# A change to a kernel

A Trainium2 kernel in raw Bass. Each change is traced through the code before it is run; then its result is given, and at the end why.

## The inputs

From the reference program:

~~~python
D_MODEL = 1024
BATCH = 1
SEQ = 1024
DEPTH = 2
DEC_BATCH = 8
DEC_SEQ = 4
PAST_LEN = 8192
PAGE_SIZE = 128
N_EVEN = (DEPTH + 1) // 2
N_ODD = DEPTH // 2
GLA_HEADS = 4
GLA_V_WIDTH = D_MODEL // 2
GLA_DV = GLA_V_WIDTH // GLA_HEADS
GLA_DK = GLA_DV // 2
GLA_K_WIDTH = GLA_HEADS * GLA_DK
GLA_RANK = 16
GLA_TAU = 16.0
GLA_CHUNK = 16
S5_WIDTH = D_MODEL - GLA_V_WIDTH
S5_GROUP = 16
S5_GROUPS = S5_WIDTH // S5_GROUP
S5_STATE = 64
LRU_WIDTH = D_MODEL
LRU_BLOCKS = 8
LRU_BLOCK = LRU_WIDTH // LRU_BLOCKS
LRU_C = 8.0
CONV_WIDTH = 4
D_FF = 4 * D_MODEL
NORM_EPS = 1e-6
EVEN_IN_WIDTH = 2 * GLA_K_WIDTH + 2 * GLA_V_WIDTH + GLA_RANK + S5_WIDTH
kernel_name = 'hybrid_gla_s5_rglru_step'
~~~

The reference program's inputs, by name, type and shape:

~~~text
x_prompt: float32 [1, 1024, 1024]
x_sample: float32 [8, 4, 1024]
state_gla: float32 [1, 8, 4, 64, 128]
state_s5_re: float32 [1, 8, 32, 64]
state_s5_im: float32 [1, 8, 32, 64]
state_lru: float32 [1, 8, 1024]
state_conv: float32 [1, 8, 3, 1024]
norm_mix_even: float32 [1, 1024]
w_in_even: float32 [1, 1024, 2064]
gla_w_a2: float32 [1, 16, 256]
gla_b_a2: float32 [1, 256]
gla_norm: float32 [1, 512]
s5_a_re: float32 [1, 32, 64]
s5_a_im: float32 [1, 32, 64]
s5_log_dt: float32 [1, 32]
s5_b_re: float32 [1, 32, 64, 16]
s5_b_im: float32 [1, 32, 64, 16]
s5_c_re: float32 [1, 32, 16, 64]
s5_c_im: float32 [1, 32, 16, 64]
s5_d: float32 [1, 32, 16]
s5_w_glu: float32 [1, 512, 512]
s5_b_glu: float32 [1, 512]
w_out_even: float32 [1, 1024, 1024]
norm_mix_odd: float32 [1, 1024]
w_in_odd: float32 [1, 1024, 2048]
conv_w: float32 [1, 4, 1024]
conv_b: float32 [1, 1024]
lru_w_r: float32 [1, 8, 128, 128]
lru_b_r: float32 [1, 1024]
lru_w_i: float32 [1, 8, 128, 128]
lru_b_i: float32 [1, 1024]
lru_lam: float32 [1, 1024]
w_out_odd: float32 [1, 1024, 1024]
norm_mlp: float32 [2, 1024]
w_up: float32 [2, 1024, 4096]
w_down: float32 [2, 4096, 1024]
norm_final: float32 [1024]
~~~

## The kernel

This version passes the check below. Parts that the changes do not touch are left out, as marked.

~~~python
from contextlib import ExitStack
import concourse.bass as bass
from concourse import mybir
F32 = mybir.dt.float32
F32R = mybir.dt.float32r
ALU = mybir.AluOpType
ACT = mybir.ActivationFunctionType
P = 128
D = 1024
KT = D // P
SEQ = 1024
NB, NS = 8, 4
T = SEQ + NB * NS
CH = 352
NCH = T // CH
FT = 4 * D // P
# ... lines 17 to 49 left out
        self.var, self.per, self.first = var, per, self.n
# ... lines 51 to 55 left out
HG = FT // 2
# ... lines 57 to 75 left out
ACC = index(["u0", "u1", "u2", "norm0", "u3", "q0", "g0", "q1", "k0", "g1", "k1", "g2", "g3", "alr",
             "lg0", "v0", "lg1", "v2", "v1", "glu0", "glu1", "glu2", "glu3",
             "head0", "head1", "head2", "head3"] + [f"oute{m}" for m in range(KT)]
            + _odd + [f"outo{m}" for m in range(KT)])
S5R = index(["ab0t", "ab0r", "cd0a", "cd0b", "ab1t", "ab1r", "cd1a", "cd1b", "ef0a", "ef0b", "ab2t", "ab2r",
             "cd2a", "cd2b", "ef1a", "ef1b", "ab3t", "ab3r", "cd3a", "cd3b", "ef2a", "ef2b", "ef3a", "ef3b"])
XW = CH
UNIT = 512
RING, SPARE, NRING = (3, 0, 1), 2, 6
F0, F1 = 1, 0
UP_MARKS, DOWN_MARKS = 11, KT
X_PARTS = 36
STEP_MARKS, STEP_EVS, STEP_UNITS = UP_MARKS + DOWN_MARKS, 6 + KT, 12
AFTER = {"u0": 2, "u1": 3, "u2": 5, "u3": 6, "u4": 7, "u5": 8, "u6": 9, "u7": 11,
         "d0": 13, "d1": 15, "d2": 17, "d3": 19}
LAST_MARK = UP_MARKS + STEP_MARKS * (HG - 1)
LAST_EV = 6 + STEP_EVS * (HG - 1)
# ... lines 93 to 103 stand in the diff
    SPLIT[_name] = _at
    _at += _n
SSQ_N = KT - 1
# ... lines 107 to 114 left out
GC = 128
NGC = SEQ // GC
BL = 16
NBL = GC // BL
# ... lines 119 to 122 left out
def trunk_kernel(nc, x_t, w_stream, w_mlp, par_d, par5_d, cst_d, w_a2, w_ri, st_gla, odd_lru, odd_conv,
# ... lines 124 to 130 left out
    with ExitStack() as ctx:
        def sem(name):
            return ctx.enter_context(nc.semaphore(name))
# ... lines 134 to 154 left out
        TT = sb(ctx, "TT", [P, 4, T])
# ... lines 156 to 202 left out
                S = sb(gla, "S", [P, 2, P])
# ... lines 204 to 206 left out
        X = sb(ctx, "X", [P, KT, T])
# ... lines 208 to 260 left out
        sq_done, ssq_add, first_add = sem("sq_done"), sem("ssq_add"), sem("first_add")
# ... lines 262 to 269 left out
        snap, u_sum = sem("snap"), sem("u_sum")
        raw_in = [[sem("raw_in00"), sem("raw_in01")], [sem("raw_in10"), sem("raw_in11")]]
        u_hi, u_ready = [sem("u_hi0"), sem("u_hi1")], [sem("u_ready0"), sem("u_ready1")]
        xs_temp, xs_hi, xs_ready = sem("xs_temp"), sem("xs_hi"), sem("xs_ready")
# ... lines 274 to 311 left out
        def read_wait(eng, name):
            t = ACC[name]
            eng.wait_ge(acc_read[t % 2], t // 2 + 1)
        def s5_done_wait(eng, name):
            eng.wait_ge(s5_done, S5R[name] + 1)
        def s5_read_wait(eng, name):
# ... lines 318 to 323 stand in the diff
        def late(n):
            return (WH[:, SPARE, 0:XW], WH[:, SPARE, XW:2 * XW], TR[:, 0, :], XZ[:, 4, :],
                    WL[:, SPARE, 0:XW], WL[:, SPARE, XW:2 * XW], TR[:, 1, :], TR[:, 2, :])[n]
        def xs(layer, name, i, part):
            if name == "b11":
                return early(4 * part + i)
            if name == "t1":
# ... lines 331 to 337 stand in the diff
            n = 3 * i + ("c3", "c2", "c4").index(name)
            return HB[:, 4 * (n // 6):4 * (n // 6) + 2, :].rearrange("p a b -> p (a b)")[:, n % 6 * XW:(n % 6 + 1) * XW]
        def ring(w, u):
            at = u % NRING % 2 * UNIT
            return w[:, RING[u % NRING // 2], at:at + UNIT]
# ... lines 343 to 345 left out
        B_CHAIN, B_P24 = ms[:, 0, 0:XW], ms[:, 1, 0:XW]
        B_P3, B_F0, B_F1 = acc[:, 1, 0, 0:XW], acc[:, 1, 1, 0:XW], acc[:, 0, 0, 0:XW]
        B_NORM = (acc[:, 0, 1, :], acc[:, 0, 2, :], acc[:, 1, 2, :])
        SN = [TT[:, 2, n * XW:(n + 1) * XW] for n in range(3)]
# ... lines 350 to 371 left out
        def _(sp):
# ... lines 373 to 433 left out
            read_wait(sp, "lg1")
# ... lines 435 to 470 left out
            for i, k in enumerate(ORDER):
# ... lines 472 to 476 left out
                sp.dma_start(X[:, k, :], xz_scr[k]).then_inc(x_in[k], 16)
# ... lines 478 to 480 left out
            def load_mlp(layer):
                def load(slot, n, units):
                    sp.wait_ge(u_ready[layer], units)
# ... lines 484 to 496 left out
                load(F0, 4 * HG - 4, u + 6)
                load(F1, 4 * HG - 3, u + 8)
                load(F0, 4 * HG - 2, u + 12)
                load(F1, 4 * HG - 1, u + 12)
            load_mlp(0)
            sp.wait_ge(u_ready[0], LAST_UNIT + 4)
# ... lines 503 to 507 left out
            for c in range(NCH):
                for k in range(0, KT, 2):
                    sp.wait_ge(y_ready, c * KT + k + 2)
                    sp.dma_start(y_t.rearrange("k p t -> p k t")[:, k:k + 2, cols_of(c)], X[:, k:k + 2, cols_of(c)])\
# ... lines 512 to 515 left out
        def _(pool):
            for n in range(POOL_LOADS):
                if n == STREAM["eo1"]:
                    done_wait(pool, "glu3")
                    pool.memset(QM[1][:, :], 0.0).then_inc(qm_zero, 1)
                if n >= RAW:
# ... lines 522 to 544 stand in the diff
            weight_sums(0)
            weight_sums(1)
            for m in range(1, KT):
# ... lines 548 to 553 left out
        def _(pe):
# ... lines 555 to 560 left out
            def product(t, slots, cols, ops, nk=KT, xn=None, ks=None, free=False, beside=None, passes=PASSES):
                ks = ks or range(nk)
                for at, k in enumerate(ks):
                    if xn is not None:
                        pe.wait_ge(xl_done, xn + at + 1)
                    s, col = slots(k), cols(k)
                    for c in range(NCH):
                        for i, (w, x) in enumerate(passes):
# ... lines 569 to 593 left out
            def norm_sum(r):
                pe.wait_ge(ssq_add, SSQ_N * r)
# ... lines 596 to 680 left out
            def cd_ef(q):
                def part(k):
# ... lines 683 to 694 left out
            def values(tiles, beside=None):
                n = STREAM["v0"]
                for j in tiles:
# ... lines 698 to 700 left out
                    for b in range(3):
# ... lines 702 to 706 left out
                        at = (3 * j + b) * GC
# ... lines 708 to 756 left out
            def gla_front(it):
# ... lines 758 to 767 left out
                for i in range(NBL):
                    at, keys = (c * NBL + i) * 2 * BL, (i + 1) * BL
# ... lines 770 to 817 left out
            def sample_outputs(p):
# ... lines 819 to 822 left out
                for e in range(2):
                    h, at = 2 * p + e, p * 64 + e * 32
# ... lines 825 to 844 left out
            for it in range(2 * NGC):
# ... lines 846 to 849 left out
                else:
                    read_wait(pe, "glu3")
# ... lines 852 to 865 left out
            for h in range(4):
                t = ACC[f"head{h}"]
                pe.wait_ge(sq_done, KT + h + 1)
# ... lines 869 to 876 left out
            def first_outputs():
                n, t = STREAM["eo0"], ACC["oute0"]
                split_wait(pe, n)
                for pair in ((0, 1), (2, 3)):
                    for j in range(2):
                        if pair[0] == 0:
                            claim(t + j)
                        for k in pair:
                            if j == 0:
                                pe.wait_ge(xl_done, SPLIT["o"] + k + 1)
                            for c in range(NCH):
                                for i, (w, x) in enumerate(PASSES):
# ... lines 889 to 891 left out
                        if pair[1] == 3:
                            last.then_inc(acc_done[(t + j) % 2], 1)
            first_outputs()
            for j in range(2, KT):
                n, t, last = STREAM["eo0"] + j // 2, ACC[f"oute{j}"], j == KT - 1
# ... lines 897 to 900 left out
            def norm_row(r):
                pe.wait_ge(ssq_add, SSQ_N * r)
                for b, (_, lo, hi) in zip(B_NORM, NSUM):
                    pe.matmul(b[:, 0:hi - lo], ones[:, :], TT[:, 3, lo:hi], start=True, stop=True).then_inc(sum_done, 1)
            def mlp(layer, r):
# ... lines 906 to 912 stand in the diff
                                             stop=stop and i == 3 and j == 2, skip_group_check=chain)
                    last.then_inc(mark[layer], 1)
                def up(u0, units, evs, snaps, first=False):
                    def ready(j):
                        pe.wait_ge(u_ready[layer], units + (j + 1))
                    ready(0)
                    if not first:
                        pe.wait_ge(evict[layer], evs - 1)
                    segment(B_CHAIN, u0, "b11", True, False, True, wait=first)
                    if first:
                        read_wait(pe, "oute6" if layer == 0 else "outo6")
                        read_wait(pe, "oute7" if layer == 0 else "outo7")
                    segment(B_F0, u0, "p1", True, False, wait=first)
                    ready(1)
                    pe.wait_ge(snap, 3 * HG * layer + snaps + 1)
                    segment(B_CHAIN, u0 + 1, "t1", False, False, True, wait=first)
                    if first:
                        norm_row(r)
                    ready(2)
                    segment(B_P24, u0 + 2, "b21", True, True, wait=first)
                    segment(B_F0, u0 + 2, "p2", False, True, wait=first)
                    ready(3)
                    pe.wait_ge(snap, 3 * HG * layer + snaps + 2)
                    segment(B_CHAIN, u0 + 3, "t2", False, False, True, wait=first)
                    ready(4)
                    segment(B_P3, u0 + 4, "b22", True, True, wait=first)
                    ready(5)
                    pe.wait_ge(snap, 3 * HG * layer + snaps + 3)
                    segment(B_CHAIN, u0 + 5, "t3", False, True, True, wait=first)
# ... lines 942 to 947 left out
                    segment(B_P24, u0 + 7, "n4", True, True, wait=first)
                    segment(B_F1, u0 + 7, "p2", False, True)
                def down_weight(w, u0, m, k):
                    at = (1 - k) * 2 * P + m % 2 * P
                    return ring(w, u0 + m // 2)[:, at:at + P]
                def down(u0, units, evs, hiddens):
                    pe.wait_ge(h_ready, FT * layer + hiddens)
                    for m in range(KT):
                        if m % 2 == 0:
                            pe.wait_ge(u_ready[layer], units + (m // 2 + 1))
# ... lines 958 to 964 left out
                def first_sum():
                    pe.wait_ge(fin_add, SSQ_N)
# ... lines 967 to 974 left out
                def last_down(u0):
                    pe.wait_ge(u_ready[layer], LAST_UNIT + 4)
# ... lines 977 to 1001 left out
                with pe.Fori(0, HG - 1) as i:
                    units, evs = i * STEP_UNITS + 8, i * STEP_EVS + 6
# ... lines 1004 to 1037 left out
            project(f"gate{KT - 1}", f"gate{KT - 1}", free=True)
            project_pair(("outo0", "outo1"), ("outo0", "outo1"), SPLIT["mix"])
            for m in range(2, KT):
# ... lines 1041 to 1048 stand in the diff
                act.wait_ge(x_in[k], 16)
                act.activation(XH[:, k, :], X0[:, k, :], ACT.Identity, scale=p_col(G_NORM[0], k)).then_inc(xh_done, 1)
            def first_square(k):
                act.wait_ge(xl_done, SPLIT["norm0"] + k + 1)
                act.activation(X0[:, k, :], X0[:, k, :], ACT.Square).then_inc(sq_done, 1)
            def first_root():
# ... lines 1055 to 1061 left out
                read_wait(act, "norm0")
# ... lines 1063 to 1066 left out
            def hi(n, loads=0):
# ... lines 1068 to 1071 left out
                act.activation(WH[:, n % SLOTS, :], WR[:, n % RAW, :], ACT.Copy).then_inc(w_hi, 1)
# ... lines 1073 to 1079 left out
            def square(r, i, k):
                if i >= 4:
                    act.wait_ge(ssq_add, SSQ_N * (r - 1) + i - 3)
                act.activation(TT[:, (i - 1) % 3 if i else 3, :], X[:, k, :], ACT.Square).then_inc(sq_done, 1)
            def unit_hi(layer, u, source):
# ... lines 1085 to 1087 left out
                act.activation(out, source, ACT.Copy).then_inc(u_hi[layer], 1)
            def up_hi(layer, j, u, free, raws, sums):
                if free is not None:
                    act.wait_ge(mark[layer], free)
                if j in (0, 2):
                    act.wait_ge(raw_in[layer][F0], raws)
                elif j in (6, 7):
                    act.wait_ge(raw_in[layer][F1], raws)
                else:
                    act.wait_ge(u_sum, 4 * HG * layer + sums + {1: 1, 3: 2, 4: 3, 5: 4}[j])
                unit_hi(layer, u, up_source(j))
            def down_hi(layer, j, u, free, raws):
                act.wait_ge(mark[layer], free)
                for f in (F0, F1):
                    act.wait_ge(raw_in[layer][f], raws)
                unit_hi(layer, u, down_source(j))
            def x_split(r):
                layer = r // 2
                order = X_ORDER[layer]
                def free_row(n):
                    q = n // 3
                    if layer == 0 and q < 4:
                        return
                    if q == KT - 1:
                        done_wait(act, "oute7" if layer == 0 else "outo7")
# ... lines 1113 to 1139 stand in the diff
                act.wait_ge(mark[layer], after)
                act.activation(SN[n], B_CHAIN, ACT.Copy).then_inc(snap, 1)
# ... lines 1142 to 1148 stand in the diff
                else:
                    act.wait_ge(xl_done, SPLIT["mix"] + KT)
# ... lines 1151 to 1157 stand in the diff
                    if j in ((1, 3, 5) if layer == 0 else (4, 5, 6)):
# ... lines 1159 to 1174 stand in the diff
                    act.activation(RS[:, lo:up], b[:, 0:up - lo], ACT.Ln, bias=few[:, 0:1], scale=1.0 / D).then_inc(sum_read, 1)
                act.wait_ge(sum_read, 3 * r)
                act.activation(RS[:, :], RS[:, :], ACT.Exp, scale=-0.5).then_inc(rs_ready, 1)
                for i in range(4):
                    act.activation(xs(layer, "n4", i, 0), x_temp("c4", i), ACT.Copy).then_inc(xs_hi, 1)
            def residual(r):
                def x_hi(i, k):
                    act.activation(XH[:, k, :], X[:, k, :], ACT.Identity, scale=p_col(G_NORM[r], k)).then_inc(xh_done, 1)
# ... lines 1183 to 1194 left out
                for i, (b, lo, up) in enumerate(NSUM):
                    act.wait_ge(sum_done, 3 * (r - 1) + i + 1)
                    act.activation(RS[:, lo:up], ms[:, b, 0:up - lo], ACT.Ln, bias=few[:, 0:1], scale=1.0 / D)\
# ... lines 1198 to 1200 left out
            def last_norm():
# ... lines 1202 to 1208 left out
                for c in range(NCH):
                    for m in range(KT):
                        act.wait_ge(fin_read, c * KT + m + 1)
                        if m >= 4:
                            if c:
                                act.wait_ge(fin_used, (c - 1) * SSQ_N + m - 3)
# ... lines 1215 to 1217 left out
                        act.activation(TT[:, row, cols_of(c)], X[:, m, cols_of(c)], ACT.Square).then_inc(fin_sq, 1)
# ... lines 1219 to 1221 left out
            def read_ab(q):
                s5_done_wait(act, f"ab{q}t")
                act.activation(WIN[:, :, :, :].rearrange("p r g n -> p r (g n)"), ms[:, :, :], ACT.Copy).then_inc(s5_read, 1)
# ... lines 1225 to 1227 left out
                act.activation(T7[:, :].rearrange("p (c g) -> p g c", g=GQ), ms[:, 0, 0:P].rearrange("p (g c) -> p g c", g=GQ), ACT.Copy).then_inc(s5_read, 1)
# ... lines 1229 to 1235 left out
            def read_cd_back(q):
                flat = VV(q).rearrange("p r q n -> p (r q n)")
                s5_done_wait(act, f"cd{q}b")
                act.activation(flat[:, 6 * YW:8 * YW], ms[:, 0, 0:2 * YW], ACT.Copy).then_inc(s5_read, 1)
# ... lines 1240 to 1242 left out
            def read_ef(q, halves=(0, 1)):
                for half in halves:
# ... lines 1245 to 1247 left out
                    act.activation(G[:, 4 * half * YW:4 * (half + 1) * YW].rearrange("p (j e n) -> p e j n", e=2, n=YW),
                                   ms[:, :, 0:2 * YW].rearrange("p e (j n) -> p e j n", n=YW), ACT.Copy).then_inc(s5_read, 1)
            def read_u(q):
# ... lines 1251 to 1254 left out
                act.activation(cut(RAW_U[q]), bank(t), ACT.Copy).then_inc(acc_read[t % 2], 1)
# ... lines 1256 to 1281 left out
            def silu(h):
                read_wait(act, f"g{h}")
# ... lines 1284 to 1291 left out
            act.activation(WH[:, 0, 0:512], WR[:, 0, 0:512], ACT.Copy).then_inc(w_part, 1)
            act.activation(WH[:, 0, 512:1024], WR[:, 0, 512:1024], ACT.Copy).then_inc(w_hi, 1)
# ... lines 1294 to 1375 left out
            act.activation(WAH[0:LR, :], wa2[0:LR, :], ACT.Copy).then_inc(wa_hi, 1)
            read_wait(act, "alr")
            act.activation(ALH[0:LR, :], ALR[:, :], ACT.Copy).then_inc(al_hi, 1)
# ... lines 1379 to 1399 left out
            def z_hi(k):
                act.activation(XH[:, k, :], ZS[k], ACT.Copy).then_inc(xh_done, 1)
# ... lines 1402 to 1410 left out
            def read_kt(it):
# ... lines 1412 to 1414 left out
                act.activation(KTR[:, it % 2, :], ms[:, 0, 0:P], ACT.Copy).then_inc(kt_ready, 1)
            for m in range(4):
# ... lines 1417 to 1421 left out
                read_wait(act, f"glu{m}")
                act.activation(XH[:, 4 + m, :], ZS[m], ACT.Copy).then_inc(xh_done, 1)
                if m < 2:
                    hi(20 + m)
            def head_square(h):
                if h >= 2:
                    act.wait_ge(gg_done, h - 1)
                act.activation(TT[:, h % 2, :], (Q, K)[h % 2][:, h // 2, :], ACT.Square).then_inc(sq_done, 1)
            for it in range(2 * NGC):
# ... lines 1431 to 1435 left out
                act.activation(K[:, p, c * GC:(c + 1) * GC], glb[:, GLB[2 + b], GC:2 * GC], ACT.Copy).then_inc(o_read, 1)
# ... lines 1437 to 1448 left out
            act.activation(K[:, :, SEQ:T], four[:, :, 1, :], ACT.Copy).then_inc(so_read, 1)
# ... lines 1450 to 1454 left out
            def head_hi(h):
                act.wait_ge(gg_done, h + 1)
                act.activation(XH[:, h, :], (Q, K)[h % 2][:, h // 2, :], ACT.Copy).then_inc(xh_done, 1)
            for first in (0, 2):
# ... lines 1459 to 1463 left out
                for h in (first, first + 1):
                    read_wait(act, f"head{h}")
# ... lines 1466 to 1474 left out
            def mlp(layer):
                def squared(u, tiles):
                    act.wait_ge(t_ready, FT * layer + tiles)
                    act.activation(TT[:, u, :], TT[:, u, :], ACT.Square).then_inc(h_sq, 1)
                def rounded(u, tiles, free):
                    act.wait_ge(mark[layer], free)
                    act.wait_ge(h_sq, FT * layer + tiles)
                    act.activation(HH[:, u, :], TT[:, u, :], ACT.Copy).then_inc(h_hi, 1)
                def step(i, last=False):
# ... lines 1484 to 1486 left out
                    snapshot(layer, 0, m + 1, e)
                    up_hi(layer, 5, 13, m, None, i * 4 + 4)
                    up_hi(layer, 6, 14, m + AFTER["u0"], i * 32 + 32, None)
                    snapshot(layer, 1, m + 3)
                    up_hi(layer, 7, 15, m + AFTER["u1"], i * 32 + 32, None)
                    snapshot(layer, 2, m + 6)
# ... lines 1493 to 1495 left out
                    squared(0, i * 2 + 3)
                    down_hi(layer, 3, 19, m + AFTER["u5"], i * 32 + 48)
                    def following(j, after):
                        if not last:
                            up_hi(layer, j, 20 + j, m + AFTER[after], i * 32 + 64, i * 4 + 8)
# ... lines 1501 to 1508 stand in the diff
                snapshot(layer, 2, 6)
                up_hi(layer, 0, 8, AFTER["u2"], 32, None)
# ... lines 1511 to 1519 stand in the diff
                for u in range(2):
                    rounded(u, FT - 1 + u, LAST_MARK)
                if layer == 0:
# ... lines 1523 to 1538 left out
            def decays_of(n):
# ... lines 1540 to 1544 left out
                read_wait(act, f"r{n}")
# ... lines 1546 to 1555 left out
            def gelu_gate(m):
                read_wait(act, f"gate{m}")
                act.activation(TT[:, 0, :], TT[:, 0, :], ACT.Gelu_apprx_tanh).then_inc(gelu_done, 1)
            def mix_hi(k):
                act.wait_ge(hb_ready, k + 1)
                act.activation(XH[:, k, :], HB[:, k, :], ACT.Copy).then_inc(xh_done, 1)
            for n in range(2):
                read_wait(act, f"xb{n}")
                hi(STREAM[f"xb{n}"] + SLOTS)
            act.wait_ge(lam_dve, 2)
            for n in range(KT - 1):
# ... lines 1567 to 1573 left out
                if n < KT - 2:
                    read_wait(act, f"xb{n + 2}")
# ... lines 1576 to 1586 left out
            read_wait(act, f"r{n}")
# ... lines 1588 to 1606 left out
        def _(dve):
            step = Chain(dve, dve_step)
            link = step.link
            def tt(out, a, b, op):
                return dve.tensor_tensor(out, a, b, op)
            def stt(out, a, scalar, b, op0, op1):
                return dve.scalar_tensor_tensor(out=out, in0=a, scalar=scalar, in1=b, op0=op0, op1=op1)
            def lo_part(dst, src, hi, want):
                dve.wait_ge(xh_done, want)
                tt(dst, src, hi.bitcast(F32), ALU.subtract).then_inc(xl_done, 1)
# ... lines 1617 to 1620 left out
            def first_sum(k):
                dve.wait_ge(sq_done, k + 1)
# ... lines 1623 to 1625 left out
            def scale_u(q):
                read_wait(dve, f"u{q}")
# ... lines 1628 to 1630 left out
                def part(dst, lo, hi, l):
# ... lines 1632 to 1635 left out
                part(UR[:, L - NS:L, NB + NC:CW], SEQ, T, NS).then_inc(ur_done, 1)
# ... lines 1637 to 1772 left out
            def build_angles(q):
# ... lines 1774 to 1777 left out
                t, rest = tn
                count = over(c_("count").unsqueeze(1), shape)
# ... lines 1780 to 2063 left out
            def head_gate(h):
                o = (Q, K)[h % 2][:, h // 2, :]
                dve.wait_ge(g_in[h % 2], 16 * (h // 2 + 1))
                dve.wait_ge(sq_done, KT + h + 1)
# ... lines 2068 to 2094 left out
            def add_to_residual(m, t, per5=0, before=None):
                dve.wait_ge(acc_done[t % 2], per5 + (t // 2 + 1))
                if before is not None:
                    dve.wait_ge(acc_read[t % 2], before)
                tt(cut(X[:, m, :]), cut(X[:, m, :]), bank(t), ALU.add).then_inc(acc_read[t % 2], 1)
            def sum_square(r, k):
                dve.wait_ge(sq_done, sq_base(r) + k + 1)
                if k > 1:
                    dve.wait_ge(ssq_add, SSQ_N * (r - 1) + k - 1)
                tt(TT[:, 3, :], TT[:, 3, :], TT[:, (k - 1) % 3, :], ALU.add).then_inc(ssq_add, 1)
            def unit_lo(layer, u, count, source):
                dve.wait_ge(u_hi[layer], count)
# ... lines 2107 to 2109 left out
                tt(out, source, high, ALU.subtract).then_inc(u_ready[layer], 1)
            def up_lo(layer, j, u, units):
                unit_lo(layer, u, units, up_source(j))
            def x_rests(r):
# ... lines 2114 to 2120 stand in the diff
                    else:
                        ins = stt(out, source, gain, high, ALU.mult, ALU.subtract)
                    ins.then_inc(xs_ready, 1)
                def x(i, c):
# ... lines 2125 to 2155 stand in the diff
                for j in range(KT):
                    name = f"oute{j}" if layer == 0 else f"outo{j}"
                    if layer == 0:
                        dve.wait_ge(x_in[order[j]], 32)
# ... lines 2160 to 2169 stand in the diff
                    if j in ((1, 3, 5) if layer == 0 else (4, 5, 6)):
# ... lines 2171 to 2182 stand in the diff
                    stt(XL[:, i, :], X[:, i, :], p_col(G_NORM[r], i), XH[:, i, :].bitcast(F32), ALU.mult, ALU.subtract)\
                        .then_inc(xl_done, 1)
                dve.wait_ge(evict[0], LAST_EV)
                for m in range(KT):
                    dve.wait_ge(mark[0], LAST_MARK + m + 1)
                    tt(cut(X[:, m, :]), cut(X[:, m, :]), down_bank(m), ALU.add).then_inc(evict[0], 1)
# ... lines 2189 to 2199 left out
            def mlp(layer):
                s0, s1, s2 = SN
                t0, t1 = TT[:, 0, :], TT[:, 1, :]
                chunk = [slice(c * XW, (c + 1) * XW) for c in range(3)]
# ... lines 2204 to 2206 left out
                def c11(m, e, n):
                    dve.wait_ge(snap, 3 * HG * layer + n + 1)
# ... lines 2209 to 2213 left out
                def c12(m, e, n):
                    dve.wait_ge(snap, 3 * HG * layer + n + 3)
                    dve.wait_ge(mark[layer], m + 7)
                    tt(t0[:, chunk[1]], s2, B_P3, ALU.add).then_inc(evict[layer], 1)
                    dve.wait_ge(evict[layer], e + 3)
                    relu(t0[:, 0:2 * XW], t0[:, 0:2 * XW], slice(0, 2 * XW)).then_inc(t_ready, 1)
                def p5(n):
                    dve.wait_ge(snap, 3 * HG * layer + n + 2)
                    link(tt(s1, s1, s0, ALU.subtract))
                def c22(m):
                    dve.wait_ge(mark[layer], m + 8)
                    tt(t1[:, chunk[0]], B_CHAIN, s1, ALU.subtract)
                    relu(t1[:, chunk[1]], B_CHAIN, chunk[1]).then_inc(evict[layer], 1)
                def c21(m, e):
                    dve.wait_ge(mark[layer], m + 10)
                    dve.wait_ge(evict[layer], e + 4)
                    tt(t1[:, chunk[0]], t1[:, chunk[0]], B_P24, ALU.add).then_inc(evict[layer], 1)
                def f1(m, e):
                    dve.wait_ge(mark[layer], m + 11)
                    relu(t1[:, chunk[2]], B_F1, chunk[2]).then_inc(evict[layer], 1)
                    dve.wait_ge(evict[layer], e + 6)
                    relu(t1[:, chunk[0]], t1[:, chunk[0]], chunk[0]).then_inc(t_ready, 1)
                def hidden_lo(u, count):
                    dve.wait_ge(h_hi, FT * layer + count)
                    tt(HL[:, u, :], TT[:, u, :], HH[:, u, :].bitcast(F32), ALU.subtract).then_inc(h_ready, 1)
                def turn(i, last=False):
# ... lines 2240 to 2249 left out
                    unit_lo(layer, 17, u + 10, down_source(1))
                    c12(m, e, n)
                    unit_lo(layer, 18, u + 11, down_source(2))
# ... lines 2253 to 2258 stand in the diff
                        elif j < 4:
                            unit_lo(layer, 20 + j, u + (13 + j), down_source(j))
# ... lines 2261 to 2274 stand in the diff
                    add(5)
                    following(4)
                    add(6)
                    add(7)
                up_lo(layer, 6, 6, 7)
                up_lo(layer, 7, 7, 8)
                dve.wait_ge(ssq_add, SSQ_N * r)
                c11(0, 0, 0)
# ... lines 2283 to 2299 stand in the diff
                step.end(HG - 2)
                turn(HG - 2, True)
                for x in range(2):
# ... lines 2303 to 2305 left out
            def last_norm():
                def scale(c, k):
                    row = X[:, k, cols_of(c)]
                    stt(row, row, p_col("g_final", k), RS[:, cols_of(c)], ALU.mult, ALU.mult).then_inc(y_ready, 1)
                dve.wait_ge(evict[1], LAST_EV)
                for c in range(NCH):
                    for m in range(KT):
# ... lines 2313 to 2315 left out
                        tt(X[:, m, cols_of(c)], X[:, m, cols_of(c)], acc[:, 1 - b // 3, b % 3, 0:CH], ALU.add)\
# ... lines 2317 to 2324 left out
            def lam():
                link(dve.tensor_scalar(spt[:, :], par[:, PAR["lam"][0]:PAR["lam"][1]], 0.0, None, ALU.min))
                stt(spt[:, :], spt[:, :], 2.0, par[:, PAR["lam"][0]:PAR["lam"][1]], ALU.mult, ALU.subtract).then_inc(lam_dve, 1)
# ... lines 2328 to 2338 left out
            def take_xb(n):
# ... lines 2340 to 2348 left out
                read_wait(dve, f"xb{n}")
# ... lines 2350 to 2364 left out
            def recur(n):
                dve.wait_ge(gates_done, 3 * n + 3)
                link(stt(TT[:, 3, :], TT[:, 2, :], 1.0, TT[:, 3, :], ALU.add, ALU.mult))
                read_wait(dve, f"i{n}")
# ... lines 2369 to 2516 left out
~~~

## The check

Each version is built for the chip and then run in the instruction-level simulator with its race detector on. The run must end, and the outputs must be finite and agree with the reference within bounds. A version can fail by a data race, a semaphore race, a deadlock, NaN or inf, wrong values, a read of memory that it has not written, or a refusal by the build. The simulator fills memory that was never written with NaN and refuses most reads of bytes that still belong to an earlier tile.

## Change 1, to the kernel above

~~~diff
--- before.py
+++ after.py
@@ -93,11 +93,14 @@
 LAST_UNIT = 8 + STEP_UNITS * (HG - 1)
 X_ORDER = (ORDER, tuple(range(KT)))
 X_ROWS = ((4, 5, 6, 7, 2, 3, 0, 1), tuple(range(KT)))
-X_COUNT = {"b11": lambda i: 2 * i + 1, "t1": lambda i: 2 * i + 2, "p1": lambda i: 9 + i,
-           "b21": lambda i: 13 + 5 * i, "p2": lambda i: 14 + 5 * i, "t2": lambda i: 15 + 5 * i,
-           "b22": lambda i: 16 + 5 * i, "t3": lambda i: 17 + 5 * i, "n4": lambda i: 33 + i}
-X_SLOT = {"p1": lambda i: i, "b21": lambda i: 4 + 5 * i, "p2": lambda i: 5 + 5 * i, "t2": lambda i: 6 + 5 * i,
-          "b22": lambda i: 7 + 5 * i, "t3": lambda i: 8 + 5 * i}
+PARTS_LATE = [(name, 3) for name in ("b21", "p2")] + [("t2", 2), ("t2", 3)] \
+    + [(name, i) for name in ("b22", "t3", "n4") for i in range(4)]
+PARTS = ([(name, i) for i in range(4) for name in ("b11", "p1", "t1")]
+         + [(name, i) for i in range(3) for name in ("b21", "p2")] + [("t2", 0), ("t2", 1)] + PARTS_LATE,
+         [(name, i) for i in range(4) for name in ("b11", "t1")] + [("p1", i) for i in range(4)]
+         + [(name, i) for i in range(3) for name in ("b21", "p2")] + [("t2", 0), ("t2", 1)] + PARTS_LATE)
+X_COUNT = tuple({part: n + 1 for n, part in enumerate(parts)} for parts in PARTS)
+X_SLOT = {part: n for n, part in enumerate(p for p in PARTS[1] if p[0] not in ("b11", "t1", "n4"))}
 SPLIT = {}
 _at = 0
 for _name, _n in (("norm0", KT), ("z", 4), ("zg", 4), ("o", 4), ("norm2", KT), ("mix", 8)):
@@ -318,6 +321,8 @@
             eng.wait_ge(s5_read, S5R[name] + 1)
         def split_wait(eng, n, per=0):
             eng.wait_ge(w_ready, per + (n + 1))
+        def sq_base(r):
+            return KT + 4 + KT * (r - 1)
         def early(n):
             return (HH, HL)[n // 6][:, 2:4, :].rearrange("p a b -> p (a b)")[:, n % 6 * XW:(n % 6 + 1) * XW] \
                 if n < 12 else XZ[:, n - 12, :]
@@ -331,7 +336,7 @@
                 return early(8 + 4 * part + i)
             if name == "n4":
                 return late(4 * part + i)
-            n = X_SLOT[name](i)
+            n = X_SLOT[name, i]
             row = X_ROWS[layer][n // 3]
             return (XH, XL)[part][:, row, n % 3 * XW:(n % 3 + 1) * XW]
         def x_temp(name, i):
@@ -522,23 +527,50 @@
                     split_wait(pool, n - RAW)
                 pool.dma_start(WR[:, n % RAW, :], w_stream[n]).then_inc(w_first[n % RAW], 16)
             def weight_sums(layer):
-                def sums(units, earlier, raws, count):
+                def s1(raws):
                     pool.wait_ge(raw_in[layer][F1], raws)
-                    if earlier is not None:
-                        pool.wait_ge(u_ready[layer], earlier)
                     pool.tensor_tensor(W_SUM, W_A21, W_A22, ALU.add).then_inc(u_sum, 1)
+                def s2(units):
                     pool.wait_ge(u_ready[layer], units + 2)
                     pool.tensor_tensor(W_SUM, W_SUM, W_A11, ALU.subtract).then_inc(u_sum, 1)
+                def s4(units):
                     pool.wait_ge(u_ready[layer], units + 4)
                     pool.tensor_tensor(W_SUM, W_A12, W_SUM, ALU.subtract).then_inc(u_sum, 1)
+                def s3(count):
                     pool.wait_ge(u_sum, count)
                     pool.tensor_tensor(W_A11, W_A11, W_A21, ALU.subtract).then_inc(u_sum, 1)
+                def sums(units, earlier, raws, count):
+                    pool.wait_ge(u_ready[layer], earlier)
+                    s1(raws)
+                    s2(units)
+                    s4(units)
+                    s3(count)
+                def first(r):
+                    at = (1, 3, 5) if layer == 0 else (4, 5, 6)
+                    for j in range(KT - 1):
+                        if j < 4:
+                            k = X_ORDER[layer][j]
+                            read_wait(pool, f"oute{j}" if layer == 0 else f"outo{j}")
+                            pool.tensor_tensor(x_temp("c3", j), X[:, k, XW:2 * XW], X[:, k, 0:XW], ALU.subtract)\
+                                .then_inc(xs_temp, 1)
+                        if j == at[0]:
+                            s1(16)
+                        if j == at[1]:
+                            s2(0)
+                        if j == at[2]:
+                            s4(0)
+                            s3(4 * HG * layer + 3)
+                        if 0 < j <= (4 if layer == 0 else 6):
+                            pool.wait_ge(sq_done, sq_base(r) + j + 1)
+                            if j > 1:
+                                pool.wait_ge(ssq_add, SSQ_N * (r - 1) + j - 1)
+                            pool.tensor_tensor(TT[:, 3, :], TT[:, 3, :], TT[:, (j - 1) % 3, :], ALU.add).then_inc(ssq_add, 1)
                 if layer == 0:
                     pool.wait_ge(smk_ready, 2)
                     pool.wait_ge(sm_done, 1)
                 else:
                     pool.wait_ge(u_ready[0], LAST_UNIT + 4)
-                sums(0, None, 16, 4 * HG * layer + 3)
+                first(2 * layer + 1)
                 sums(8, 8, 32, 4 * HG * layer + 7)
                 with pool.Fori(0, HG - 2) as i:
                     sums(i * STEP_UNITS + 20, i * STEP_UNITS + 20, i * 32 + 64, i * 4 + (4 * HG * layer + 11))
@@ -906,7 +938,7 @@
                 def segment(out, unit, name, start, stop, chain=False, wait=False):
                     for i in range(4):
                         if wait:
-                            pe.wait_ge(xs_ready, X_PARTS * layer + X_COUNT[name](i))
+                            pe.wait_ge(xs_ready, X_PARTS * layer + X_COUNT[layer][name, i])
                         hi, lo = (xs(layer, name, i, part) for part in range(2))
                         for j, (w, x) in enumerate(((WH, hi), (WH, lo), (WL, hi))):
                             last = pe.matmul(out, ring(w, unit)[:, i * P:(i + 1) * P], x, start=start and i == 0 and j == 0,
@@ -1041,8 +1073,6 @@
                 project(f"outo{m}", f"outo{m}", free=(m == KT - 1))
             mlp(1, 3)
         G_NORM = ["g_mix_even", "g_mlp0", "g_mix_odd", "g_mlp1", "g_final"]
-        def sq_base(r):
-            return KT + 4 + KT * (r - 1)
         @block.scalar
         def _(act):
             def first_hi(k):
@@ -1113,27 +1143,29 @@
                     else:
                         act.wait_ge(x_free, q - 3 if layer == 0 else 3 + KT - 1 + q + 1)
                 def plain(name, i, k, c):
-                    if name in X_SLOT:
-                        free_row(X_SLOT[name](i))
+                    if name != "b11":
+                        free_row(X_SLOT[name, i])
                     act.activation(xs(layer, name, i, 0), X[:, k, c * XW:(c + 1) * XW], ACT.Identity, scale=p_col(G_NORM[r], k))\
                        .then_inc(xs_hi, 1)
-                def front(i):
+                def b11(i):
                     plain("b11", i, order[i], 0)
+                def t1(i):
                     act.wait_ge(xs_temp, KT * layer + i + 1)
                     act.activation(xs(layer, "t1", i, 0), x_temp("c3", i), ACT.Identity, scale=p_col(G_NORM[r], order[i]))\
                        .then_inc(xs_hi, 1)
-                def rest(i):
+                def p1(i):
                     plain("p1", i, order[i], 2)
-                def pair(i):
+                def outer(i):
                     plain("b21", i, order[i + 4], 0)
                     plain("p2", i, order[i + 4], 2)
+                def sum_of(name, i):
                     act.wait_ge(xs_temp, KT * layer + 4 + i + 1)
-                    free_row(X_SLOT["t2"](i))
-                    act.activation(xs(layer, "t2", i, 0), x_temp("c2", i), ACT.Copy).then_inc(xs_hi, 1)
+                    free_row(X_SLOT[name, i])
+                    temp = x_temp({"t2": "c2", "t3": "c3"}[name], i)
+                    act.activation(xs(layer, name, i, 0), temp, ACT.Copy).then_inc(xs_hi, 1)
+                def b22(i):
                     plain("b22", i, order[i + 4], 1)
-                    free_row(X_SLOT["t3"](i))
-                    act.activation(xs(layer, "t3", i, 0), x_temp("c3", i), ACT.Copy).then_inc(xs_hi, 1)
-                return front, rest, pair
+                return b11, p1, t1, outer, sum_of, b22
             def snapshot(layer, n, after, free=None):
                 if free is not None:
                     act.wait_ge(evict[layer], free)
@@ -1142,7 +1174,7 @@
             def residual_mlp(r):
                 layer = r // 2
                 order = X_ORDER[layer]
-                front, rest, pair = x_split(r)
+                b11, p1, t1, outer, sum_of, b22 = x_split(r)
                 if layer == 0:
                     act.wait_ge(s_out, 16)
                     act.wait_ge(ss_out, 32)
@@ -1151,7 +1183,10 @@
                 for j in range(KT):
                     read_wait(act, f"oute{j}" if layer == 0 else f"outo{j}")
                     if j < 4:
-                        front(j)
+                        b11(j)
+                        if layer == 0:
+                            p1(j)
+                        t1(j)
                     square(r, j, order[j])
                     if layer == 1 and j < 4:
                         hi(STREAM[f"outo{j}"] + SLOTS)
@@ -1159,16 +1194,30 @@
                         at = 2 * (1, 3, 5).index(j) if layer == 0 else 2 * (j - 4)
                         up_hi(layer, at, at, None, 16, 0)
                         up_hi(layer, at + 1, at + 1, None, 16, 0)
-                    if j == KT - 2:
+                    if layer == 1 and j == KT - 2:
                         for i in range(4):
-                            rest(i)
+                            p1(i)
                         for i in range(3):
-                            pair(i)
+                            outer(i)
+                        sum_of("t2", 0)
+                        sum_of("t2", 1)
+                    if layer == 0 and j >= 4:
+                        for i in {4: (0,), 5: (1,), 6: (2,), 7: ()}[j]:
+                            outer(i)
+                        if j == KT - 2:
+                            sum_of("t2", 0)
+                            sum_of("t2", 1)
                 act.wait_ge(ssq_add, SSQ_N * (r - 1) + 6)
                 snapshot(layer, 0, 1)
-                pair(3)
+                outer(3)
+                sum_of("t2", 2)
+                sum_of("t2", 3)
+                for i in range(4):
+                    b22(i)
+                snapshot(layer, 1, 3)
+                for i in range(4):
+                    sum_of("t3", i)
                 up_hi(layer, 6, 6, 2, 16, 0)
-                snapshot(layer, 1, 3)
                 up_hi(layer, 7, 7, 3, 16, 0)
                 for i, (b, (_, lo, up)) in enumerate(zip(B_NORM, NSUM)):
                     act.wait_ge(sum_done, 3 * (r - 1) + i + 1)
@@ -1501,8 +1550,8 @@
                         elif j < 4:
                             down_hi(layer, j, 20 + j, m + AFTER[after], i * 32 + 64)
                     following(0, "u6")
+                    squared(1, i * 2 + 4)
                     following(1, "u7")
-                    squared(1, i * 2 + 4)
                     following(2, "d0")
                     following(3, "d1")
                     following(4, "d2")
@@ -1511,9 +1560,9 @@
                 up_hi(layer, 1, 9, AFTER["u3"], None, 4)
                 up_hi(layer, 2, 10, AFTER["u4"], 32, None)
                 squared(0, 1)
+                squared(1, 2)
                 up_hi(layer, 3, 11, AFTER["u5"], None, 4)
                 up_hi(layer, 4, 12, AFTER["u6"], None, 4)
-                squared(1, 2)
                 with act.Fori(0, HG - 2) as i:
                     step(i)
                 step(HG - 2, True)
@@ -2114,7 +2163,7 @@
                 layer = r // 2
                 order = X_ORDER[layer]
                 def lo(name, i, source, gain=None):
-                    dve.wait_ge(xs_hi, X_PARTS * layer + X_COUNT[name](i))
+                    dve.wait_ge(xs_hi, X_PARTS * layer + X_COUNT[layer][name, i])
                     out, high = xs(layer, name, i, 1), xs(layer, name, i, 0).bitcast(F32)
                     if gain is None:
                         ins = tt(out, source, high, ALU.subtract)
@@ -2125,31 +2174,30 @@
                     return X[:, order[i], c * XW:(c + 1) * XW]
                 def g(i):
                     return p_col(G_NORM[r], order[i])
-                def front(i):
-                    tt(x_temp("c3", i), x(i, 1), x(i, 0), ALU.subtract).then_inc(xs_temp, 1)
-                    lo("b11", i, x(i, 0), g(i))
-                    lo("t1", i, x_temp("c3", i), g(i))
                 def temps(i):
                     c3, c2, c4 = (x_temp(name, i) for name in ("c3", "c2", "c4"))
                     link(dve.tensor_scalar(c4, x(i, 1), g(i), None, ALU.mult))
                     link(stt(c3, x(i + 4, 1), g(i + 4), c4, ALU.mult, ALU.subtract))
                     link(stt(c2, x(i, 0), g(i), c3, ALU.mult, ALU.add))
                     stt(c4, x(i + 4, 0), g(i + 4), c2, ALU.mult, ALU.subtract).then_inc(xs_temp, 1)
-                def rest(i):
+                def b11(i):
+                    lo("b11", i, x(i, 0), g(i))
+                def p1(i):
                     lo("p1", i, x(i, 2), g(i))
-                def pair(i):
+                def t1(i):
+                    lo("t1", i, x_temp("c3", i), g(i))
+                def outer(i):
                     lo("b21", i, x(i + 4, 0), g(i + 4))
                     lo("p2", i, x(i + 4, 2), g(i + 4))
-                    lo("t2", i, x_temp("c2", i))
+                def sum_of(name, i):
+                    lo(name, i, x_temp({"t2": "c2", "t3": "c3", "n4": "c4"}[name], i))
+                def b22(i):
                     lo("b22", i, x(i + 4, 1), g(i + 4))
-                    lo("t3", i, x_temp("c3", i))
-                def last(i):
-                    lo("n4", i, x_temp("c4", i))
-                return front, temps, rest, pair, last
+                return b11, p1, t1, temps, outer, sum_of, b22
             def residual_mlp(r):
                 layer = r // 2
                 order = X_ORDER[layer]
-                front, temps, rest, pair, _ = x_rests(r)
+                b11, p1, t1, temps, outer, sum_of, b22 = x_rests(r)
                 if layer == 0:
                     dve.wait_ge(s_out, 16)
                     dve.wait_ge(ss_out, 32)
@@ -2160,10 +2208,13 @@
                     add_to_residual(order[j], ACC[name])
                     read_wait(dve, name)
                     if j < 4:
-                        front(j)
+                        b11(j)
+                        if layer == 0:
+                            p1(j)
+                        t1(j)
                     else:
                         temps(j - 4)
-                    if j:
+                    if j > (4 if layer == 0 else 6):
                         sum_square(r, j)
                     if layer == 1 and j < 4:
                         lo_w(STREAM[f"outo{j}"] + SLOTS)
@@ -2171,12 +2222,22 @@
                         at = 2 * (1, 3, 5).index(j) if layer == 0 else 2 * (j - 4)
                         up_lo(layer, at, at, at + 1)
                         up_lo(layer, at + 1, at + 1, at + 2)
-                    if j == KT - 2:
+                    if layer == 1 and j == KT - 2:
                         for i in range(4):
-                            rest(i)
+                            p1(i)
                         for i in range(3):
-                            pair(i)
-                pair(3)
+                            outer(i)
+                    if layer == 0 and 4 <= j < KT - 1:
+                        outer(j - 4)
+                sum_of("t2", 0)
+                sum_of("t2", 1)
+                outer(3)
+                sum_of("t2", 2)
+                sum_of("t2", 3)
+                for i in range(4):
+                    b22(i)
+                for i in range(4):
+                    sum_of("t3", i)
             def residual(r):
                 def x_lo(i):
                     dve.wait_ge(xh_done, SPLIT[f"norm{r}"] + i + 1)
@@ -2253,6 +2314,8 @@
                     p5(n)
                     c22(m)
                     unit_lo(layer, 19, u + 12, down_source(3))
+                    c21(m, e)
+                    f1(m, e)
                     def following(j):
                         if not last:
                             up_lo(layer, j, 20 + j, u + (13 + j))
@@ -2261,14 +2324,12 @@
                     def add(k):
                         dve.wait_ge(mark[layer], m + (UP_MARKS + k + 1))
                         tt(cut(X[:, k, :]), cut(X[:, k, :]), down_bank(k), ALU.add).then_inc(evict[layer], 1)
+                    add(0)
                     following(0)
-                    c21(m, e)
+                    add(1)
                     following(1)
-                    f1(m, e)
-                    add(0)
-                    add(1)
+                    add(2)
                     following(2)
-                    add(2)
                     add(3)
                     following(3)
                     add(4)
@@ -2283,17 +2344,17 @@
                 dve.wait_ge(rs_ready, 1 + 2 * layer)
                 f0(0)
                 for i in range(4):
-                    x_rests(r)[4](i)
+                    x_rests(r)[5]("n4", i)
                 up_lo(layer, 0, 8, 9)
                 up_lo(layer, 1, 9, 10)
                 c12(0, 0, 0)
                 up_lo(layer, 2, 10, 11)
                 p5(0)
                 c22(0)
+                c21(0, 0)
+                f1(0, 0)
                 up_lo(layer, 3, 11, 12)
                 up_lo(layer, 4, 12, 13)
-                c21(0, 0)
-                f1(0, 0)
                 with dve.Fori(0, HG - 2) as i:
                     step.loop(i, 1)
                     turn(i)
~~~

### Trace

1. Hunks in order.
 - Constants: `X_COUNT` and `X_SLOT` become dicts derived from `PARTS`.
 - `sq_base` moves up within the shared scope; `xs` indexes `X_SLOT[name, i]`.
 - Pool: `sums` is cut into s1, s2, s4, s3. The new `first(r)` adds c3 differences (HB, `xs_temp`) and square sums (TT row 3, `ssq_add`).
 - PE `segment`: new count lookup.
 - ACT: `x_split` is regrouped; `residual_mlp` is reordered; `squared(1, ...)` moves earlier in the step and the prologue.
 - DVE: `front`/`rest`/`pair` are regrouped, c3 is removed, some `sum_square` calls are removed, `c21`/`f1` move earlier, and adds interleave differently.

2. Do the counts match the increment order?
 - ACT, layer 0: j=0..3 gives b11, p1, t1 each (1..12). j=4,5,6 give b21, p2 (13..18), then t2 0,1 (19,20). After the loop come b21 3, p2 3, t2 2, t2 3 (21..24), b22 (25..28), t3 (29..32) and n4 (33..36). This equals `PARTS[0]`, and 36 equals `X_PARTS`.
 - Layer 1: b11, t1 four times (1..8), p1 (9..12), then the same tail.
 - DVE issues the same order. Its t2 0,1 come after its loop, still following outer(2). `x_rests(r)[5]` is the sixth returned function, `sum_of`, and its map has "n4".
 - All lookups agree.

3. Slots from `PARTS[1]` without b11, t1, n4: p1 0..3, b21/p2 of 0..2 in 4..9, t2 0,1 in 10,11, b21 3 in 12, p2 3 in 13, t2 2,3 in 14,15, b22 16..19, t3 20..23. That is 24 slots in 8 rows of three. ACT calls `free_row` for every non-b11 `plain` and for t2 and t3.

4. In layer 0, p1(0) is now written at j=0 to slot 0, row 4, where `free_row` returns without a wait. Can PE still be reading XH/XL rows 4..7 for oute1..7? `first_outputs` visits only pairs (0,1),(2,3). `STREAM["eo0"] + j // 2` gives two output tiles per 1024-column block, so four k tiles of 128 each, and `SPLIT["o"]` has four entries for rows 0..3. Rows 4..7 hold the glu values, consumed before oute0. The Trainium skill's PSUM page says MATMULs start and complete in program order, so oute0's acc completion, which ACT reaches through `read_wait`, covers them. Lines 897-900 are left out; the printed block arithmetic fits this reading.

5. Pool's c3: who orders its read of X and write of HB? Pool does `read_wait(pool, "oute{j}")`, which is met by DVE's `add_to_residual` increment. So X is complete. DVE's `s_out`, `ss_out` and `x_in` waits precede that add, so Pool inherits them although it lacks its own. In layer 1, outo0 requires every mix split, so reads of HB by `mix_hi` and by the rests are over.

6. Later uses of c3. ACT t1 waits `xs_temp` 8·layer+i+1. DVE's `lo("t1")` waits `xs_hi` for t1(i), so it sees Pool's write transitively. DVE `temps(i)` overwrites c3(i) only after its own t1 rests, hence after ACT's read. Could Pool's and DVE's `xs_temp` increments interchange? DVE's fifth increment follows t1(3), which needed ACT after `xs_temp` 4. Ordered.

7. The square chain. Layer 0: Pool takes j=1..4 and DVE 5..7; layer 1: Pool 1..6 and DVE 7.
 - Each term waits `sq_done` at `sq_base(r)`+j+1 (layer 0, j=1: 14) and, for j>1, `ssq_add` base+j-1.
 - DVE j=5 waits base+4, Pool's last in layer 0; in layer 1 j=7 waits base+6.
 - Seven increments per r remain, each forced after the last, so two producers do not make the count ambiguous.
 - Pool waits on its own preceding sum, so no stale TT row 3 is read. ACT's wait for base+6 still precedes the overwrite of TT row 2 by `SN`.

8. Does Pool's new program order form a cycle with `up_hi`?
 - Layer 0: at j=1 Pool does c3(1), then s1. ACT j=1 does b11, p1, t1, square, up_hi 0, up_hi 1 (`u_sum` 1). Pool reaches s1 without needing those units.
 - At j=3, s2 needs `u_ready` 2, given by DVE at j=1; ACT's unit 3 needs `u_sum` 2. At j=5, s4 needs `u_ready` 4 from j=3; units 4 and 5 need `u_sum` 3 and 4.
 - Pool's sum(1) is reached after s1; ACT's square(4) needs base+1.
 - Layer 1 has the same chain at j=4,5,6; Pool's sum(6) follows s3, and square(7) needs only base+4.
 - W_SUM is rewritten only after `u_ready` 2 and 4, so its readers are done. W_A11 is overwritten after `u_sum` 3.

9. Start of the MLP. PE's b11 needs `xs_ready` 10; snapshot 0 waits mark 1. ACT then does outer(3), t2, b22 and snapshot(1, 3), where mark 3 is the t1 segment. That segment needs snap 1 and t1 parts already ready. PE's t2 needs snap 2 and t2 3, both given without needing t3. The t3 parts follow snapshot 1 and precede ACT's wait for mark 6, which snapshot 2 needs; no loop. Unit 6 waits mark 2, already passed, and is needed only after t3.

10. Moved `c21`, `f1` and `squared(1)`. Prologue: `f1(0, 0)` needs mark 11, reached with units 0..7 and n4, all produced earlier; units 11 and 12 are not needed. `squared(1, 2)` then waits `t_ready` 2, which DVE now issues before unit 11. In a middle step ACT's following(0) needs mark m+9, then `squared(1)` needs f1; f1 comes before DVE's unit 20, and its mark m+11 depends on the current step's units alone. In the last step the followings are down units 20 to 23, and only following(4) is skipped.

11. Moved adds. add(0) waits m+12, add(1) m+13, add(2) m+14. Those downs need units 16 and 17 and hidden tiles, not 20..22. The `evict` order c21, f1, adds is unchanged, and `u_ready` order too, so PE's counts mean the same events.

12. Operand check: Pool's new operands, X, HB and TT, are SBUF tensors, none in PSUM, and partitions match one to one, so no core reads another's partitions. `read_wait`, `x_temp` and `sq_base` are defined in the enclosing scope.

13. Forecast: no fault follows from the printed lines. The riskiest access is the early p1 write to XH/XL row 4, closed by the outputs' reading only k 0..3 together with `read_wait(act, f"oute{j}")`. Pool's HB write is closed by its wait on DVE's add. The left-out lines keep a moderate risk; a pass is expected.

Verdict before the run: it passes the check (chance of passing: 83 in 100).

### Result

The version passed the check. It also gave the right result on a Trainium2 chip.

## Why change 1 passed

A near version failed with a data race:

~~~text
RaceCondition: Single-core race (core 0)
WRITE(TT) without proper synchronization with prior op READ(TT) which is Pool instruction #119, but this WRITE is only synchronized with Pool instructions through #118.
Prior Instruction I-688 :  PL TensorTensor wait:S[ssq_add]>=19 out=[dt.float32@TT_set+3168:[[4224, 128], [1, 1056]]] in=[dt.float32@TT_set+3168:[[4224, 128], [1, 1056]], dt.float32@TT_set+2112:[[4224, 128], [1, 1056]]] op=AluOpType.add  update:S[ssq_add]++1
Current Instruction I-7899 : ACT Activation wait:S[mark1]>=1 out=[dt.float32@TT_set+2112:[[4224, 128], [1, 352]]] in=[dt.float32@ms_set:[[1024, 128], [1, 352]], 0, 1, 0] func=ActivationFunctionType.Copy  update:S[snap]++1
~~~

From that version to this one:

~~~diff
--- before.py
+++ after.py
@@ -1208,4 +1208,5 @@
                             sum_of("t2", 0)
                             sum_of("t2", 1)
+                act.wait_ge(ssq_add, SSQ_N * (r - 1) + 6)
                 snapshot(layer, 0, 1)
                 outer(3)
~~~

The tightest place is TT row 2. `SN = [TT[:, 2, n * XW:(n + 1) * XW] for n in range(3)]` lies on a row of square-sum operands, last used by j = 6 (j = 7 reads row 0). In layer 1 this change gives j = 1..6 of those sums to Pool, and j = 6 reads `TT[:, (j - 1) % 3, :]`, row 2. ACT's `square(7)` waits only for base + 4 (18 when r = 3), and `mark[1]` at 1 needs, of the MLP's inputs, just the b11 parts and weight unit 0, so neither waits for that read. The unchanged `act.wait_ge(ssq_add, SSQ_N * (r - 1) + 6)` waits for 7·2 + 6 = 20, the count that Pool's j = 6 sum itself produces, before `snapshot(layer, 0, 1)` writes row 2.

The near version lacks exactly that line. Its message shows the pair: I-688 waits `ssq_add` at 19, which is j = 6, and reads TT at +2112 = 2·1056; I-7899 writes the same start after `mark1` alone. Pool's #118 is likely s3, which `up_hi` 5 reaches through `u_sum`. The rule for these two instructions, that ACT's overwrite must be ordered after the completion of Pool's read, follows from the message; the counts come from the code.

The trace in hindsight. Step 7 decided it: "ACT's wait for base+6 still precedes the overwrite of TT row 2" is the ordering whose removal gave the race, though the step gave it only as base+6; with r = 3 the count is 20, produced by Pool's j = 6 sum. Recounted, step 9's `xs_ready` 10 is the count of layer 0 only; in layer 1 it is 36 + 7 = 43. Step 13 ranked the early p1 write as riskiest, whereas the near version shows TT row 2 failing once one wait is gone. Step 4 rested on left-out lines for oute2 onward, and step 9 on the unprinted use of unit 6. The simulator pass settles the doubt about both in its own model, and the chip run gave the right result.

To carry over. When partial sums move to another engine and a later write reuses their operand row, check that the writer waits for the count that the last reader of that row produces, per layer, rather than for an earlier count or an unrelated mark.
